# Re-timing of the modulation row-sum schedule (`turn`) across the query, key and value projections of the first layer

A Trainium2 kernel in Tile, reviewed for correctness before it was run.

## The reference

~~~python
import math
import jax, jax.numpy as jnp
from jax import lax
import numpy as np
D_MODEL = 1024
BATCH = 1
SEQ = 1024
DEPTH = 2
GRID_W = 64
CTX_LEN = 256
N_MIXERS = 2
MIXER_ATTN = 0
MIXER_POOL = 1
N_HEADS = 8
HEAD_DIM = 64
V_DIM = 2 * HEAD_DIM
QK_WIDTH = N_HEADS * 2 * HEAD_DIM
V_WIDTH = N_HEADS * V_DIM
ROPE_BASE = 10000.0
ROPE_PAIRS_PER_AXIS = HEAD_DIM // 4
POOL_WINDOWS = (2, 4, 8, 16)
N_POOL_GROUPS = len(POOL_WINDOWS)
POOL_GROUP = D_MODEL // N_POOL_GROUPS
D_FF = -(-8 * D_MODEL // (3 * 256)) * 256
Q_BLOCK = 128
ALPHA = (2.0 * DEPTH) ** 0.25
BETA = (8.0 * DEPTH) ** -0.25
LN_EPS = 1e-5
N_MOD = 6
N_ATTN_LAYERS = (DEPTH + 1) // 2
N_POOL_LAYERS = DEPTH // 2
kernel_name = "hybrid_diffattn_pool_dit_backbone"
def layer_norm(x, g, b):
    xf = x.astype(jnp.float32)
    mu = jnp.mean(xf, axis=-1, keepdims=True)
    var = jnp.mean(jnp.square(xf - mu), axis=-1, keepdims=True)
    return ((xf - mu) * lax.rsqrt(var + LN_EPS) * g + b).astype(x.dtype)
def adaln_params(cond, w_mod, b_mod):
    m = jax.nn.silu(cond) @ w_mod + b_mod
    return jnp.split(m, N_MOD, axis=-1)
def modulate(h, shift, scale):
    return h * (1 + scale) + shift
def axial_rope_tables(rows, dtype):
    row = jnp.repeat(jnp.arange(rows, dtype=jnp.float32), GRID_W)
    col = jnp.tile(jnp.arange(GRID_W, dtype=jnp.float32), rows)
    inv = jnp.power(ROPE_BASE, -jnp.arange(ROPE_PAIRS_PER_AXIS, dtype=jnp.float32) / ROPE_PAIRS_PER_AXIS)
    ang = jnp.concatenate([row[:, None] * inv, col[:, None] * inv], axis=-1)
    cos = jnp.cos(ang)[:, None, None, :].astype(dtype)
    sin = jnp.sin(ang)[:, None, None, :].astype(dtype)
    return cos, sin
def apply_rope(x, cos, sin):
    half = HEAD_DIM // 2
    x1, x2 = x[..., :half], x[..., half:]
    return jnp.concatenate([x1 * cos - x2 * sin, x1 * sin + x2 * cos], axis=-1)
def project_q(h, w_qkv):
    B, S = h.shape[:2]
    return (h @ w_qkv[:, :QK_WIDTH]).reshape(B, S, N_HEADS, 2, HEAD_DIM)
def project_kv(h, w_qkv):
    B, S = h.shape[:2]
    kv = h @ w_qkv[:, QK_WIDTH:]
    k = kv[..., :QK_WIDTH].reshape(B, S, N_HEADS, 2, HEAD_DIM)
    v = kv[..., QK_WIDTH:].reshape(B, S, N_HEADS, V_DIM)
    return k, v
def diff_softmax_mix(q, k, v, lam):
    s = jnp.einsum('bqhmd,bkhmd->bhmqk', q * (HEAD_DIM ** -0.5), k).astype(jnp.float32)
    p = jax.nn.softmax(s, axis=-1)
    a = p[:, :, 0] - lam * p[:, :, 1]
    return jnp.einsum('bhqk,bkhe->bqhe', a.astype(v.dtype), v)
def diff_head_out(o, subln_g, lam_init, w_o):
    B, Q = o.shape[:2]
    of = o.astype(jnp.float32)
    of = of * lax.rsqrt(jnp.mean(of * of, axis=-1, keepdims=True) + LN_EPS) * subln_g * (1.0 - lam_init)
    return of.astype(o.dtype).reshape(B, Q, V_WIDTH) @ w_o
def latent_diff_attention(q_l, k_all, v_all, lam):
    B, S = q_l.shape[:2]
    n_blk = S // Q_BLOCK
    qb = jnp.moveaxis(q_l.reshape(B, n_blk, Q_BLOCK, N_HEADS, 2, HEAD_DIM), 1, 0)
    ob = lax.map(lambda q: diff_softmax_mix(q, k_all, v_all, lam), qb)
    return jnp.moveaxis(ob, 0, 1).reshape(B, S, N_HEADS, V_DIM)
def multiscale_pool(h, w_pool, pool_scale):
    B, S, D = h.shape
    hf = h.astype(jnp.float32)
    cs = jnp.concatenate([jnp.zeros((B, 1, D), jnp.float32), lax.cumsum(hf, axis=1)], axis=1)
    t = jnp.arange(S)
    outs = []
    for g, w in enumerate(POOL_WINDOWS):
        lo = jnp.clip(t - w // 2, 0, S)
        hi = jnp.clip(t + w - w // 2, 0, S)
        cg = cs[..., g * POOL_GROUP:(g + 1) * POOL_GROUP]
        mean = (cg[:, hi] - cg[:, lo]) / (hi - lo).astype(jnp.float32)[None, :, None]
        outs.append(mean - hf[..., g * POOL_GROUP:(g + 1) * POOL_GROUP])
    pooled = jnp.stack(outs, axis=2).astype(h.dtype)
    y = jnp.einsum('bsgi,gio->bsgo', pooled, w_pool).reshape(B, S, D)
    return y * pool_scale
def swiglu(h, w_in, w_out):
    g, u = jnp.split(h @ w_in, 2, axis=-1)
    return (jax.nn.silu(g) * u) @ w_out
def reads_context(layer):
    return (layer % N_MIXERS) == MIXER_ATTN
def setup_inputs(seed: int = 0) -> dict:
    key = jax.random.key(seed)
    ks = jax.random.split(key, 16)
    D = D_MODEL
    f32 = jnp.float32
    return {
        "x": jax.random.normal(ks[0], (BATCH, SEQ, D), f32),
        "c": jax.random.normal(ks[1], (BATCH, D), f32),
        "ctx": jax.random.normal(ks[2], (BATCH, CTX_LEN, D), f32),
        "c_ctx": jax.random.normal(ks[3], (D,), f32),
        "w_mod": jax.random.normal(ks[4], (DEPTH, D, N_MOD * D), f32) * (0.5 * D ** -0.5),
        "b_mod": jax.random.normal(ks[5], (DEPTH, N_MOD * D), f32) * 0.01,
        "ln_g": 1.0 + 0.02 * jax.random.normal(ks[6], (DEPTH, 2, D), f32),
        "ln_b": 0.02 * jax.random.normal(ks[7], (DEPTH, 2, D), f32),
        "attn_w_qkv": jax.random.normal(ks[8], (N_ATTN_LAYERS, D, QK_WIDTH + QK_WIDTH + V_WIDTH), f32) * D ** -0.5,
        "attn_lambda": 0.1 * jax.random.normal(ks[9], (N_ATTN_LAYERS, 4, HEAD_DIM), f32),
        "attn_subln_g": 1.0 + 0.02 * jax.random.normal(ks[10], (N_ATTN_LAYERS, V_DIM), f32),
        "attn_w_o": jax.random.normal(ks[11], (N_ATTN_LAYERS, V_WIDTH, D), f32) * (V_WIDTH ** -0.5 * BETA),
        "pool_w": jax.random.normal(ks[12], (N_POOL_LAYERS, N_POOL_GROUPS, POOL_GROUP, POOL_GROUP), f32) * (POOL_GROUP ** -0.5 * BETA),
        "pool_scale": 0.5 + 0.05 * jax.random.normal(ks[13], (N_POOL_LAYERS, D), f32),
        "ffn_w_in": jax.random.normal(ks[14], (DEPTH, D, 2 * D_FF), f32) * D ** -0.5,
        "ffn_w_out": jax.random.normal(ks[15], (DEPTH, D_FF, D), f32) * (D_FF ** -0.5 * BETA),
    }
def reference(x, c, ctx, c_ctx, w_mod, b_mod, ln_g, ln_b, attn_w_qkv, attn_lambda, attn_subln_g,
              attn_w_o, pool_w, pool_scale, ffn_w_in, ffn_w_out):
    n_lat = x.shape[1]
    rows = n_lat // GRID_W
    cos, sin = axial_rope_tables(rows, x.dtype)
    h_ctx = ctx
    for i in range(DEPTH):
        mixer = i % N_MIXERS
        ctx_later = any(reads_context(j) for j in range(i + 1, DEPTH))
        sh1, sc1, g1, sh2, sc2, g2 = adaln_params(c[:, None, :], w_mod[i], b_mod[i])
        csh1, csc1, cg1, csh2, csc2, cg2 = adaln_params(c_ctx, w_mod[i], b_mod[i])
        hx = modulate(x, sh1, sc1)
        hc = modulate(h_ctx, csh1, csc1)
        if mixer == MIXER_ATTN:
            a = i // N_MIXERS
            lam_init = 0.8 - 0.6 * math.exp(-0.3 * i)
            lp = attn_lambda[a].astype(jnp.float32)
            lam = jnp.exp(jnp.sum(lp[0] * lp[1])) - jnp.exp(jnp.sum(lp[2] * lp[3])) + lam_init
            w_qkv = attn_w_qkv[a]
            k_c, v_c = project_kv(hc, w_qkv)
            q_l = apply_rope(project_q(hx, w_qkv), cos, sin)
            k_l, v_l = project_kv(hx, w_qkv)
            k_l = apply_rope(k_l, cos, sin)
            k_all = jnp.concatenate([k_c, k_l], axis=1)
            v_all = jnp.concatenate([v_c, v_l], axis=1)
            y_lat = diff_head_out(latent_diff_attention(q_l, k_all, v_all, lam),
                                  attn_subln_g[a], lam_init, attn_w_o[a])
            if ctx_later:
                q_c = project_q(hc, w_qkv)
                y_ctx = diff_head_out(diff_softmax_mix(q_c, k_c, v_c, lam),
                                      attn_subln_g[a], lam_init, attn_w_o[a])
        else:
            p = i // N_MIXERS
            y_lat = multiscale_pool(hx, pool_w[p], pool_scale[p])
            if ctx_later:
                y_ctx = multiscale_pool(hc, pool_w[p], pool_scale[p])
        x = layer_norm(ALPHA * x + g1 * y_lat, ln_g[i, 0], ln_b[i, 0])
        x = layer_norm(ALPHA * x + g2 * swiglu(modulate(x, sh2, sc2), ffn_w_in[i], ffn_w_out[i]),
                       ln_g[i, 1], ln_b[i, 1])
        if ctx_later:
            h_ctx = layer_norm(ALPHA * h_ctx + cg1 * y_ctx, ln_g[i, 0], ln_b[i, 0])
            h_ctx = layer_norm(ALPHA * h_ctx + cg2 * swiglu(modulate(h_ctx, csh2, csc2), ffn_w_in[i], ffn_w_out[i]),
                               ln_g[i, 1], ln_b[i, 1])
    return x
_drawn_inputs = setup_inputs
def setup_inputs(seed=0):
    import zlib
    import numpy as np
    out = dict(_drawn_inputs(seed))
    spreads = {}
    factors = {'ctx': 5.329, 'b_mod': 8.0, 'attn_lambda': 8.0, 'attn_subln_g': 33.722, 'pool_scale': 8.0}
    for name, (base, spread) in spreads.items():
        noise = np.random.default_rng([zlib.crc32(name.encode()), seed]).standard_normal(out[name].shape)
        drawn = base * np.exp(spread * noise) if base else spread * noise
        out[name] = __import__('jax').numpy.asarray(drawn.astype(out[name].dtype))
    for name, factor in factors.items():
        out[name] = (out[name] * factor).astype(out[name].dtype)
    return out
~~~

## The kernel before

This version passed the check below.

Parts that the change does not touch are left out, as marked.

~~~python
import math
from contextlib import ExitStack
import numpy as np
import concourse.bass as bass
import concourse.tile as tile
from concourse import mybir
from concourse.masks import make_identity
from concourse._compat import with_exitstack
F32 = mybir.dt.float32
F32R = mybir.dt.float32r
AF = mybir.ActivationFunctionType
ALU = mybir.AluOpType
AX = mybir.AxisListType
PSUM = bass.MemoryType.PSUM
DRAM = bass.MemoryType.DRAM
P = 128
D = 1024
KT = D // P
T = 1024
CTX = 256
TA = T + CTX
NH = 8
HD = 64
NTT = TA // P
FF = 2816
NFF = FF // P
DEPTH = 2
ALPHA = (2.0 * DEPTH) ** 0.25
EPS = 1e-5
LAM_INIT = 0.8 - 0.6 * math.exp(0.0)
QSCALE = HD ** -0.5
WINDOWS = (2, 4, 8, 16)
GRID_W = 64
ROPE_BASE = 10000.0
RAW, AOP, CT, QD = 6, 3, 8, 4
EDGE = 160
@with_exitstack
def backbone(ctx: ExitStack, tc: tile.TileContext, a: dict, out: bass.AP):
    nc = tc.nc
    V, S, G, PE, SP = nc.vector, nc.scalar, nc.gpsimd, nc.tensor, nc.sync
    const = ctx.enter_context(tc.tile_pool(name="const", bufs=1))
    def ctile(shape, name, dt=F32):
        return const.tile(shape, dt, name=name, tag=name)
# ... lines 44 to 62 left out
    modv = [ctile([P, 48], f"modv{l}") for l in range(2)]
    def small_loads(pool):
        lamv = pool.tile([P, 4, HD], F32, name="lamv", tag="lamv")
        SP.dma_start(lng, a["lng"])
        SP.dma_start(lnb, a["lnb"])
        SP.dma_start(subg, a["subg"])
        SP.dma_start(pscale, a["pscale"])
        SP.dma_start(lamv, a["lam"].partition_broadcast(P))
        prod = pool.tile([P, 2, HD], F32, name="lamprod", tag="lamprod")
        V.tensor_tensor(prod[:, 0, :], lamv[:, 0, :], lamv[:, 1, :], ALU.mult)
        V.tensor_tensor(prod[:, 1, :], lamv[:, 2, :], lamv[:, 3, :], ALU.mult)
        ls = ctile([P, 2], "lamsum")
        V.reduce_sum(ls, prod, axis=AX.X)
        le = ctile([P, 2], "lamexp")
        S.activation(le, ls, AF.Exp)
        V.scalar_tensor_tensor(neglam, le[:, 1:2], -LAM_INIT, le[:, 0:1], ALU.add, ALU.subtract)
    dram = ctx.enter_context(tc.tile_pool(name="dram", bufs=1, space=DRAM))
    q_d = [dram.tile([4, 2, 2, 32, T], F32, name=f"q_d{g}", tag=f"q_d{g}") for g in range(4)]
    k_d = [dram.tile([4, 2, 2, 32, TA], F32, name=f"k_d{g}", tag=f"k_d{g}") for g in range(4)]
    v_d = [dram.tile([4, P, NTT, P], F32, name=f"v_d{g}", tag=f"v_d{g}") for g in range(2)]
    def gemv_half(pool, psum, pstag, l, b, tags, bufs, wpool):
        acc = pool.tile([P, 512], F32, name="gacc", tag=tags[0], bufs=bufs[0])
        for k2 in range(KT // 2):
            wt = wpool.tile([P, 2, 512], F32, name="gw", tag=tags[1], bufs=bufs[1])
            SP.dma_start(wt, a["w_mod"][l, k2 * 2 * P:(k2 + 1) * 2 * P, b * 512:(b + 1) * 512]
                         .rearrange("(k p) f -> p k f", p=P))
            for i in range(2):
                k = 2 * k2 + i
                if k == 0:
                    V.tensor_scalar(acc, wt[:, i, :], sc_sb[:, 0, 0:1], None, ALU.mult)
                else:
                    V.scalar_tensor_tensor(acc, wt[:, i, :], sc_sb[:, k, 0:1], acc, ALU.mult, ALU.add)
        pg = psum.tile([P, 4, P], F32, name="pg", tag=pstag)
        for i in range(4):
            PE.matmul(pg[:, i, :], lhsT=acc[:, i * P:(i + 1) * P], rhs=ones_f, start=True, stop=True)
        V.tensor_tensor(modv[l][:, b * 4:(b + 1) * 4], pg[:, :, 0], bmod[:, l, b * 4:(b + 1) * 4], ALU.add)
    with ExitStack() as actx:
        pe = actx.enter_context(tc.tile_pool(name="pe", bufs=1, reuse_waits="tile"))
        pw = actx.enter_context(tc.tile_pool(name="pw", bufs=1, reuse_waits="tile"))
        pt_ = actx.enter_context(tc.tile_pool(name="pt", bufs=1, reuse_waits="tile"))
        pa = actx.enter_context(tc.tile_pool(name="pa", bufs=1, reuse_waits="tile"))
        psA = actx.enter_context(tc.tile_pool(name="psA", bufs=8, reuse_waits="tile", space=PSUM))
        def split_w(shape, src, scale=None):
            wr = pe.tile(shape, F32, name="wr", tag="wr", bufs=2)
            SP.dma_start(wr, src)
            wh = pw.tile(shape, F32R, name="wh", tag="wh", bufs=6)
            wl = pw.tile(shape, F32R, name="wl", tag="wl", bufs=6)
            if scale is None:
                S.copy(wh, wr)
                sub_hi(wl, wr, wh)
            else:
                S.activation(wh, wr, AF.Copy, scale=scale)
                flat = "p a b -> p (a b)"
                V.scalar_tensor_tensor(wl.rearrange(flat), wr.rearrange(flat), scale,
                                       wh.bitcast(F32).rearrange(flat), ALU.mult, ALU.subtract)
            return wh, wl
        def weights_v(g):
            parts = []
            for k2 in range(KT // 2):
                wh, wl = split_w([P, 2, 512], a["w_v"][g, :, 2 * k2:2 * k2 + 2, :])
                parts += [(wh[:, 0, :], wl[:, 0, :]), (wh[:, 1, :], wl[:, 1, :])]
            return parts
        def project_v(g, parts):
            for tt in list(range(2, NTT)) + [0, 1]:
                turn()
                ts_ = slice(tt * P, (tt + 1) * P)
                ps = psA.tile([P, 512], F32, name="mm", tag="mm")
                for k in range(KT):
                    wh, wl = parts[k]
                    PE.matmul(ps, lhsT=hT_hi[:, k, ts_], rhs=wh, start=(k == 0), stop=False)
                    PE.matmul(ps, lhsT=hT_hi[:, k, ts_], rhs=wl, start=False, stop=False)
                    PE.matmul(ps, lhsT=hT_lo[:, k, ts_], rhs=wh, start=False, stop=(k == KT - 1))
                vt = pa.tile([P, 4, P], F32, name="vt", tag="vt", bufs=3)
                S.copy(vt, ps.rearrange("p (h e) -> p h e", e=P))
                S.dma_start(v_d[g][:, :, tt].rearrange("h p e -> p h e"), vt)
        def mm3(ps, w, k, t0, n):
            wh, wl = w
            hi, lo = hT_hi[:, k, t0:t0 + n], hT_lo[:, k, t0:t0 + n]
            PE.matmul(ps[:, 0:n], lhsT=wh[:, k, :], rhs=hi, start=(k == 0), stop=False)
            PE.matmul(ps[:, 0:n], lhsT=wh[:, k, :], rhs=lo, start=False, stop=False)
            PE.matmul(ps[:, 0:n], lhsT=wl[:, k, :], rhs=hi, start=False, stop=(k == KT - 1))
        def weights_qk(kind, g):
            return [split_w([P, KT, P], a["w_qk"][kind, g, s], QSCALE if kind == 0 else None) for s in range(2)]
        def finish_qk(kind, g, t0, n, pp):
            dst = (q_d, k_d)[kind][g]
            ot = pe.tile([P, 2, 2, 512], F32R, name="ot", tag="ot", bufs=2)
            for s in range(2):
                hi, lo = ot[:, 0, s, 0:n], ot[:, 1, s, 0:n]
                if t0 < CTX:
                    S.copy(hi, pp[s][:, 0:n])
                    sub_hi(lo, pp[s][:, 0:n], hi)
                    continue
                cs = slice(t0 - CTX, t0 - CTX + n)
                ta = pe.tile([P, 512], F32, name="ta", tag="ta", bufs=2)
                tb = pe.tile([P, 512], F32, name="tb", tag="tb", bufs=2)
                V.tensor_tensor(ta, pp[s], cosT[:, cs], ALU.mult)
                V.tensor_tensor(tb, pp[1 - s], sinT[:, cs], ALU.mult)
                G.tensor_tensor(ta, ta, tb, ALU.subtract if s == 0 else ALU.add)
                S.copy(hi, ta)
                G.tensor_tensor(lo, ta, hi.bitcast(F32), ALU.subtract)
            tsl = slice(t0 - (CTX if kind == 0 else 0), t0 - (CTX if kind == 0 else 0) + n)
            for m in range(4):
                S.dma_start(dst[m, :, :, :, tsl].rearrange("s f d t -> d s f t"),
                            ot[m * 32:(m + 1) * 32, :, :, 0:n].bitcast(F32))
        SPANS = [(CTX, 512), (CTX + 512, 512), (0, CTX)]
        def project_qk(kind, g, spans, w):
            for (t0, n) in spans:
                pp = []
                for s in range(2):
                    ps = psA.tile([P, 512], F32, name="mm", tag="mm")
                    for k in range(KT):
                        mm3(ps, w[s], k, t0, n)
                    pp.append(ps)
                    turn()
                finish_qk(kind, g, t0, n, pp)
        def modulated(k, xk, sc, sh, t0, n):
            S.activation(xk, xk, AF.Identity, scale=sc, bias=sh)
            S.copy(hT_hi[:, k, t0:t0 + n], xk)
            G.tensor_tensor(hT_lo[:, k, t0:t0 + n], xk, hT_hi[:, k, t0:t0 + n].bitcast(F32), ALU.subtract)
        hT_hi = pt_.tile([P, KT, TA], F32R, name="hT_hi", tag="hT_hi")
        hT_lo = pt_.tile([P, KT, TA], F32R, name="hT_lo", tag="hT_lo")
        banks = [[psA.tile([P, 512], F32, name="mm", tag="mm") for _ in range(2)] for _ in range(3)]
        def modulate_latents(k):
            wm = pe.tile([P, KT, 256], F32, name="wm", tag="ot", bufs=2)
            if k == 0:
                for i in range(0, KT, 2):
                    SP.dma_start(wm[:, i:i + 2], a["w_mod0"][k, :, i:i + 2])
            else:
                SP.dma_start(wm, a["w_mod0"][k])
            xk = pa.tile([P, T], F32, name="xk", tag="xk", bufs=2)
            SP.dma_start(xk, a["xT"][k * P:(k + 1) * P, :])
            if k == 0:
                SP.dma_start(bmod, a["bmod"])
            acc = pa.tile([P, 2, 256], F32, name="acc", tag="gacc", bufs=2)
            for i in range(KT):
                if i < 2:
                    V.tensor_scalar(acc[:, i, :], wm[:, i, :], sc_sb[:, i, 0:1], None, ALU.mult)
                else:
                    V.scalar_tensor_tensor(acc[:, i % 2, :], wm[:, i, :], sc_sb[:, i, 0:1], acc[:, i % 2, :],
                                           ALU.mult, ALU.add)
            pm = psA.tile([P, 2, P], F32, name="pm", tag="mm")
            for i in range(2):
                for j in range(2):
                    PE.matmul(pm[:, i, :], lhsT=acc[:, j, i * P:(i + 1) * P], rhs=ones_f, start=(j == 0), stop=(j == 1))
            sh, sc = modv[0][:, k:k + 1], modv[0][:, 8 + k:9 + k]
            V.tensor_tensor(sh, pm[:, 0, 0:1], bmod[:, 0, k:k + 1], ALU.add)
            V.scalar_tensor_tensor(sc, pm[:, 1, 0:1], 1.0, bmod[:, 0, 8 + k:9 + k], ALU.add, ALU.add)
            modulated(k, xk, sc, sh, CTX, T)
        for k in range(KT + 2):
            if k < KT:
                modulate_latents(k)
            if k == 1:
                wk = weights_qk(1, 0)
                wq = weights_qk(0, 0)
                first = [(1, wk, 0), (1, wk, 1), (0, wq, 0)]
            if k == KT - 1:
                cosT = pe.tile([P, T], F32, name="cosT", tag="cosT")
                sinT = pe.tile([P, T], F32, name="sinT", tag="sinT")
                SP.dma_start(cosT, a["cosT"])
                SP.dma_start(sinT, a["sinT"])
                w1 = weights_qk(0, 1)
            if k >= 2:
                for (kind, w, c), pp in zip(first, banks):
                    for s in range(2):
                        mm3(pp[s], w[s], k - 2, *SPANS[c])
        for (kind, w, c), pp in zip(first, banks):
            finish_qk(kind, 0, *SPANS[c], pp)
        cx = []
        def load_context():
            for k2 in range(2):
                cx.append(pa.tile([P, 4, CTX], F32, name="xk", tag="xk", bufs=2))
                SP.dma_start(cx[-1], a["ctxT"][k2 * 512:(k2 + 1) * 512, :].rearrange("(k p) t -> p k t", p=P))
        def context():
            V.tensor_scalar(modx[:, 8:16], modx[:, 8:16], 1.0, None, ALU.add)
            for k2 in range(2):
                xk = cx[k2]
                for k in range(4 * k2, 4 * k2 + 4):
                    modulated(k, xk[:, k % 4, :], modx[:, 8 + k:9 + k], modx[:, k:k + 1], 0, CTX)
        GWL = 3
        turns = [(b, k2, 1) for b in range(4) for k2 in range(4)] + [(b, k2, 0) for b in range(4, 12) for k2 in range(4)]
        loaded, todo, summed = [], [], []
        def load_rows():
            if len(loaded) < len(turns):
                b, k2, _ = turns[len(loaded)]
                loaded.append(pa.tile([P, 2, 512], F32, name="gw", tag="gw", bufs=GWL + 1))
                SP.dma_start(loaded[-1], a["w_mod"][0, k2 * 2 * P:(k2 + 1) * 2 * P, b * 512:(b + 1) * 512]
                             .rearrange("(k p) f -> p k f", p=P))
        def sum_rows():
            acc, b, j = todo.pop()
            pg = psA.tile([P, 4, P], F32, name="pg", tag="mm")
            for i in range(4):
                PE.matmul(pg[:, i, :], lhsT=acc[:, i * P:(i + 1) * P], rhs=ones_f, start=True, stop=True)
            summed.append((calls[0] + (1 if j and b == 3 else 3), pg, b, j))
        def vector():
            _, pg, b, j = summed.pop(0)
            V.tensor_tensor((modx if j else modv[0])[:, b * 4:(b + 1) * 4], pg[:, :, 0], bmod[:, 0, b * 4:(b + 1) * 4], ALU.add)
            if j and b == 3:
                context()
        done, calls = [0], [0]
        accs = [None]
        quiet = [0]
        def turn():
            if quiet[0]:
                quiet[0] -= 1
                return
            calls[0] += 1
            if summed and summed[0][0] <= calls[0]:
                vector()
            if todo:
                sum_rows()
            if done[0] == 12 and not cx:
                load_context()
            if done[0] == len(turns):
                return
            b, k2, j = turns[done[0]]
            load_rows()
            wt = loaded[done[0]]
            for i in range(2):
                k = 2 * k2 + i
                if k == 0:
                    accs[0] = pa.tile([P, 512], F32, name="gacc", tag="gacc", bufs=2)
                    V.tensor_scalar(accs[0], wt[:, i, :], sc_sb[:, 0, j:j + 1], None, ALU.mult)
                else:
                    V.scalar_tensor_tensor(accs[0], wt[:, i, :], sc_sb[:, k, j:j + 1], accs[0], ALU.mult, ALU.add)
            if k2 == 3:
                todo.append((accs[0], b, j))
            done[0] += 1
        steps = [(0, 0, SPANS[1:2])] + [(0, g, SPANS[0:2]) for g in range(1, 4)] + [(2, 0, None), (1, 0, SPANS[2:])]
        steps += [(1, g, SPANS) for g in range(1, 4)] + [(2, 1, None)]
        for _ in range(GWL):
            load_rows()
        def weights(kind, g):
            return weights_v(g) if kind == 2 else weights_qk(kind, g)
        w = wq
        for si, (kind, g, spans) in enumerate(steps):
            nxt = None
            if si + 1 < len(steps):
                nxt = w1 if si == 0 else weights(*steps[si + 1][0:2])
            if si == 1:
                small_loads(pa)
            if si == 3:
                quiet[0] = 2
            if kind == 2:
                project_v(g, w)
            else:
                project_qk(kind, g, spans, w)
            w = nxt
        assert not todo and done[0] == len(turns)
        while summed:
            vector()
    edge = ctx.enter_context(tc.tile_pool(name="edge", bufs=1, side="right"))
    edge.tile([P, EDGE // 4], F32, name="edge", tag="edge")
    phh = ctx.enter_context(tc.tile_pool(name="phh", bufs=1, side="right", reuse_waits="tile"))
    pwt = ctx.enter_context(tc.tile_pool(name="pwt", bufs=1, side="right", reuse_waits="tile"))
    def raw(shape):
        return pwt.tile(shape, F32, name="raw", tag="raw", bufs=RAW)
    def parts(hi, lo, src, eng=None):
        S.copy(hi, src)
        (eng or V).tensor_tensor(lo, src, hi.bitcast(F32), ALU.subtract)
    def form(src):
        t = pwt.tile([P, 2, 4, P], F32R, name="aop", tag="aop", bufs=AOP)
        parts(t[:, 0], t[:, 1], src)
        return t
    def raw_o(d):
        wr = raw([P, KT, P])
        SP.dma_start(wr, a["w_o"][d])
        return wr
    sg = ctile([P, 1], "sg")
    V.tensor_scalar(sg, subg, 1.0 - LAM_INIT, None, ALU.mult)
    on = [[phh.tile([P, NH, 512], F32R, name=f"on{t}", tag=t) for t in ts] for ts in (("H0", "H1"), ("H3", "H4"))]
    with ExitStack() as bctx:
        pq = bctx.enter_context(tc.tile_pool(name="pq", bufs=1, reuse_waits="tile"))
        pb = bctx.enter_context(tc.tile_pool(name="pb", bufs=1, reuse_waits="tile"))
        psB = bctx.enter_context(tc.tile_pool(name="psB", bufs=1, space=PSUM, reuse_waits="tile"))
        def misc(shape):
            return psB.tile(shape, F32, name="misc", tag="misc", bufs=2)
        class Tile:
            def __init__(self, h, t, kk, qd, vv):
                self.h, self.t, self.kk, self.qd, self.vv = h, t, kk, qd, vv
                self.e, self.sm = [None, None], [None, None]
            def score(self, m):
                ps = psB.tile([P, 1536], F32, name=f"s{m}", tag=f"s{m}")
                q0 = (self.t % 4) * P
                for (lo_, hi_) in ((0, 512), (512, 1024), (1024, 1280)):
                    for s in range(2):
                        PE.matmul(ps[:, lo_:hi_], lhsT=self.qd[:, m, s, q0:q0 + P], rhs=self.kk[:, m, lo_:hi_],
                                  start=(s == 0), stop=(s == 1))
                mx = pb.tile([P, 1], F32, name="mx", tag="mx", bufs=4)
                V.tensor_reduce(mx, ps[:, 0:TA], axis=AX.X, op=ALU.max, negate=True)
                sm = pb.tile([P, 1], F32, name=f"sm{m}", tag=f"sm{m}", bufs=4)
                e = pb.tile([P, TA], F32, name=f"e{m}", tag=f"e{m}", bufs=3)
                S.activation(e, ps[:, 0:TA], AF.Exp, bias=mx, accum_out=sm)
                V.reciprocal(sm, sm)
                if m == 0:
                    G.tensor_scalar(e, e, sm, 1.0, ALU.mult, ALU.mult)
                else:
                    V.tensor_scalar(sm, sm, neglam, None, ALU.mult)
                self.e[m], self.sm[m] = e, sm
            def combine(self):
                V.scalar_tensor_tensor(self.e[0], self.e[1], self.sm[1], self.e[0], ALU.mult, ALU.add)
            def transpose(self, kbs):
                if kbs[0] == 0:
                    self.at = pb.tile([P, NTT, P], F32, name="at", tag="at", bufs=3)
                for kb in kbs:
                    n = min(4, NTT - kb)
                    pt = misc([P, 4, P])
                    for j in range(n):
                        PE.transpose(pt[:, j, :], self.e[0][:, (kb + j) * P:(kb + j + 1) * P], ident)
                    S.copy(self.at[:, kb:kb + n, :], pt[:, 0:n, :])
            def values(self):
                av = misc([P, P])
                for kb in range(NTT):
                    PE.matmul(av, lhsT=self.at[:, kb, :], rhs=self.vv[:, kb, :], start=(kb == 0), stop=(kb == NTT - 1))
                sq = pb.tile([P, P], F32, name="sq", tag="sq", bufs=2)
                rs = pb.tile([P, 1], F32, name="rs", tag="rs", bufs=2)
                self.o = pb.tile([P, P], F32, name="o", tag="o", bufs=6)
                V.tensor_copy(self.o, av)
                S.activation(sq, self.o, AF.Square, accum_out=rs)
                G.tensor_scalar(rs, rs, 1.0 / P, EPS, ALU.mult, ALU.add)
                G.tensor_tensor(rs, rs, mhalf[:, 0:1], ALU.pow)
                G.tensor_scalar(self.o, self.o, rs, 1.0, ALU.mult, ALU.mult)
        def gather(tiles):
            h, c = tiles[0].h, tiles[0].t // 4
            pt = misc([P, 512])
            for i, t in enumerate(tiles):
                PE.transpose(pt[:, i * P:(i + 1) * P], t.o, ident)
            hi, lo = on[c][0][:, h, :], on[c][1][:, h, :]
            S.activation(hi, pt, AF.Copy, scale=sg)
            V.scalar_tensor_tensor(lo, pt, sg, hi.bitcast(F32), ALU.mult, ALU.subtract)
        seq = []
        def step(i):
            n = len(seq)
            if i < n:
                seq[i].score(0)
            if 2 <= i <= n + 1:
                seq[i - 2].transpose((0,))
            if 3 <= i <= n + 2:
                seq[i - 3].values()
            if i >= 7 and (i - 7) % 4 == 0:
                gather(seq[i - 7:i - 3])
            if 1 <= i <= n:
                seq[i - 1].combine()
            if i < n:
                seq[i].score(1)
            if 2 <= i <= n + 1:
                seq[i - 2].transpose((4, 8))
        for h in range(NH):
            g, hl = h // 2, h % 2
            kk = pq.tile([P, 2, TA], F32R, name="kk", tag="kk", bufs=2)
            SP.dma_start(kk.bitcast(F32), k_d[g][2 * hl:2 * hl + 2].rearrange("m s f d t -> (s f d) m t"))
            qds = []
            for c in range(2):
                qd = pq.tile([P, 2, 2, 512], F32R, name="qd", tag="qd", bufs=3)
                for m in range(2):
                    for r in range(2):
                        SP.dma_start(qd[r * 64:(r + 1) * 64, m].bitcast(F32),
                                     q_d[g][2 * hl + m, :, :, :, c * 512:(c + 1) * 512]
                                     .rearrange("s f d t -> (f d) s t"))
                qds.append(qd)
                if c == 0:
                    vv = pq.tile([P, NTT, P], F32, name="vv", tag="vv", bufs=2)
                    SP.dma_start(vv, v_d[h // 4][h % 4])
            for t in range(8):
                seq.append(Tile(h, t, kk, qds[t // 4], vv))
                step(len(seq) - 1)
        wo_raw = [raw_o(d) for d in range(RAW)]
        wo_form = [form(wo_raw[0][:, 4 * q:4 * q + 4]) for q in range(2)]
        for i in range(len(seq), len(seq) + 4):
            step(i)
    pz = ctx.enter_context(tc.tile_pool(name="pz", bufs=1, side="right", reuse_waits="tile"))
    phx = ctx.enter_context(tc.tile_pool(name="phx", bufs=1, side="right", reuse_waits="tile"))
    pf = ctx.enter_context(tc.tile_pool(name="pf", bufs=1, reuse_waits="tile"))
    psM = ctx.enter_context(tc.tile_pool(name="psM", bufs=4, space=PSUM, reuse_waits="tile"))
    psL = ctx.enter_context(tc.tile_pool(name="psL", bufs=4, space=PSUM, reuse_waits="tile"))
    def bank():
        return psM.tile([P, 512], F32, name="mm", tag="mm")
    def lbank():
        return psL.tile([P, 512], F32, name="ln", tag="ln")
    zT = pz.tile([P, KT, T], F32, name="zT", tag="zT")
    chunk = [slice(0, 512), slice(512, 1024)]
    def ct():
        return pf.tile([P, 512], F32, name="ct", tag="ct", bufs=CT)
    def s1():
        return pf.tile([P, 512], F32, name="s1", tag="s1", bufs=2)
    def quad(dt=F32R):
        return pf.tile([P, 2, 512], dt, name="quad", tag="quad", bufs=QD)
    def row_tile():
        return pf.tile([P, D], F32, name="xn", tag="quad", bufs=QD)
    def ln_rows(t, dst):
        t0 = t * P
        st = pf.tile([P, 2, 6], F32, name="st", tag="st", bufs=4)
        pp = []
        for hf in range(2):
            p_ = lbank()
            for j in range(4):
                PE.transpose(p_[:, j * P:(j + 1) * P], zT[:, hf * 4 + j, t0:t0 + P], ident)
            V.bn_stats(st[:, hf, :], p_)
            pp.append(p_)
        mv = pf.tile([P, 2], F32, name="mv", tag="mv", bufs=4)
        V.bn_aggr(mv, st.rearrange("p a b -> p (a b)"))
        V.tensor_scalar(mv[:, 1:2], mv[:, 1:2], EPS / (ALPHA * ALPHA), None, ALU.add)
        G.tensor_tensor(mv[:, 1:2], mv[:, 1:2], mhalf[:, 0:1], ALU.pow)
        nb = pf.tile([P, 1], F32, name="nb", tag="nb", bufs=4)
        V.scalar_tensor_tensor(nb, mv[:, 0:1], -1.0, mv[:, 1:2], ALU.mult, ALU.mult)
        for hf in range(2):
            S.activation(dst[:, hf * 512:(hf + 1) * 512], pp[hf], AF.Identity, bias=nb, scale=mv[:, 1:2])
    def h_form(s):
        tag = ("H0", "H1", "x0", "H3", "H4", "x1", "x2")[s]
        return (phx if tag[0] == "x" else phh).tile([P, KT, 512], F32R, name=f"H{s}", tag=tag)
    def rows_of(t0, t1):
        rows = []
        for t in range(t0, t1):
            rows.append(row_tile())
            ln_rows(t, rows[-1])
        return rows
    def features(rows, k):
        p_ = lbank()
        for t, r in enumerate(rows):
            PE.transpose(p_[:, t * P:(t + 1) * P], r[:, k * P:(k + 1) * P], ident)
        return p_[:, 0:len(rows) * P]
    def to_x(k, cs, li, p_):
        S.activation(zT[:, k, cs], p_, AF.Identity, bias=lnb[:, li, k:k + 1], scale=lng[:, li, k:k + 1])
    def modulated(dst, k, p_, M):
        gm, bm = M
        S.activation(dst, p_, AF.Identity, bias=bm[:, k:k + 1], scale=gm[:, k:k + 1])
    def put(H, i, s, t, eng=None):
        parts(H[s][:, i, :], H[s][:, 4 + i, :], t, eng)
    def forms_first(li, M, H, rows, ks):
        if not H:
            H += [h_form(0), h_form(1), phx.tile([P, KT, 512], F32, name="h", tag="x0"), None, None, None, None]
        for k in ks:
            p_ = features(rows, k)
            modulated(H[2][:, k, :], k, p_, M)
            to_x(k, chunk[0], li, p_)
            put(H, k % 4, k // 4, H[2][:, k, :], G)
    def forms_second(li, M, H):
        rows = rows_of(4, 8)
        H[3] = phh.tile([P, KT, 512], F32, name="hB", tag="H3")
        H[5:7] = [h_form(s) for s in range(5, 7)]
        for i in range(4):
            for k in (i, i + 4):
                p_ = features(rows, k)
# ... lines 505 to 546 left out
    def mm3(p_, wh, wl, xh, xl, first, last):
        PE.matmul(p_, lhsT=wh, rhs=xh, start=first, stop=False)
        PE.matmul(p_, lhsT=wh, rhs=xl, start=False, stop=False)
        PE.matmul(p_, lhsT=wl, rhs=xh, start=False, stop=last)
    class Made:
        def __init__(self, l, early):
            self.l, self.r, self.s1 = l, [], []
            self.forms = {}
            places = [phx.tile([P, 4, 2, 4, P], F32R, name="made", tag=t) for t in ("x2", "x1")[:1 + early]]
# ... lines 556 to 597 left out
    H = []
# ... lines 599 to 611 left out
    def ffn(l, gate, li, M, H, made, beside=None, after=None):
        class Half:
# ... lines 614 to 669 left out
            def result(self, q, p_, add, o, sg=None):
# ... lines 671 to 677 left out
                V.tensor_tensor(o, o, sg, ALU.mult)
                return o if q == 0 and not self.sg else self.at(o)
            @staticmethod
            def at(o):
# ... lines 682 to 684 left out
        def outp(d, cs, terms):
            p_ = bank()
            n = cs.stop - cs.start
            for t, (ws, at, ts) in enumerate(terms):
                w = ws[d // 2]
                for j in range(2):
                    e = 2 * (d % 2) + j
                    mm3(p_[:, 0:n], w[:, 0, e], w[:, 1, e], at[j][:, 0, ts], at[j][:, 1, ts],
                        t == 0 and j == 0, t == len(terms) - 1 and j == 1)
            accumulate(d, cs, p_[:, 0:n], gate)
        def out_raw(g, hf):
# ... lines 696 to 698 left out
        def out_weights(g, pool, tag):
            w = pool.tile([P, 4, 2, 4, P], F32R, name="wl", tag=tag)
# ... lines 701 to 706 left out
        for g in range(G2):
            last = g == G2 - 1
            sg = []
            if g == 0 or last:
# ... lines 711 to 715 left out
                if last:
                    keep = phh.tile([P, 2, 2, 512], F32R, name="keep", tag="H0")
# ... lines 718 to 784 left out
    def ln_to_pool(t0, t1):
        for t in range(t0, t1):
            if t % 4 == 0:
                xr[t // 4] = phh.tile([P, 4, D], F32, name=f"xr{t // 4}", tag=("H4", "H3")[t // 4])
# ... lines 789 to 800 left out
    NT = T // P
    zero_r = pf.tile([P, 512], F32R, name="zero_r", tag="gacc", bufs=1)
    V.memset(zero_r.bitcast(F32), 0.0)
    def pool_group(t0, n, g):
        wr = raw([P, 2, 256])
        SP.dma_start(wr, a["pool_w"][g].rearrange("(i p) o -> p i o", p=P))
        pt = phx.tile([P, 6, 512], F32R, name="pt", tag=f"x{g % 3 if t0 == 0 else 1}")
# ... lines 808 to 814 left out
        for i in range(2):
# ... lines 816 to 818 left out
            pd = bank()[:, 0:n]
            PE.matmul(pd, lhsT=zero_r[:, 0:P], rhs=zero_r[:, 0:n], start=True, stop=False)
            tiles = [t for t in range(own[0] - 1, own[-1] + 2) if 0 <= t < NT]
            for n_, t in enumerate(tiles):
# ... lines 823 to 825 left out
                PE.matmul(pd[:, lo_ - t0:hi_ - t0], lhsT=xr[t // 4][:, t % 4, ks],
                          rhs=band[:, kind, lo_ - t * P + 8:hi_ - t * P + 8],
                          start=False, stop=(n_ == len(tiles) - 1))
            S.activation(ph[:, i, :], pd, AF.Copy, scale=A1[:, k:k + 1])
            V.scalar_tensor_tensor(pl_[:, i, :], pd, A1[:, k:k + 1], ph[:, i, :].bitcast(F32),
# ... lines 831 to 837 left out
    H = []
# ... lines 839 to 842 left out
    rows = rows_of(0, 4)
    made = Made(1, False)
    for g in range(4):
        pool_group(512, 512, g)
# ... lines 847 to 849 left out
    def last_norm(t0, t1):
        if t0 == 0:
            gb.append(phh.tile([P, 2, D], F32, name="gb", tag="H3"))
            SP.dma_start(gb[0], a["lnlast"].partition_broadcast(P))
        if t0 % 4 == 0:
            xo.append(phx.tile([P, 4, D], F32, name="xo", tag=("x2", "x0")[t0 // 4]))
# ... lines 856 to 864 left out
def _rope_tables():
# ... lines 866 to 868 left out
    col = np.tile(np.arange(GRID_W, dtype=np.float32), rows)
    inv = np.power(np.float32(ROPE_BASE), -np.arange(pairs, dtype=np.float32) / np.float32(pairs)).astype(np.float32)
    ang = np.concatenate([row[:, None] * inv, col[:, None] * inv], axis=-1)
    return [np.ascontiguousarray(np.tile(f(ang).T, (4, 1)), np.float32) for f in (np.cos, np.sin)]
# ... lines 873 to 886 left out
def kernel(**inputs):
# ... lines 888 to 919 left out
    }
    nc = _bacc.Bacc("TRN2", target_bir_lowering=False, num_devices=1, dynamic_dma_scratch_size=1024)
    aps = {n: nc.dram_tensor(f"in_{n}", v.shape, mybir.dt.from_np(v.dtype), kind="ExternalInput").ap()
           for n, v in arrays.items()}
    o = nc.dram_tensor("out_0", (T, D), F32, kind="ExternalOutput").ap()
# ... lines 925 to 929 left out
~~~

## The change

The modulation vectors for context and latents are built piecewise by `turn()`, interleaved with the projection matmuls so that their loads and vector work hide behind TensorE. The change spreads the skipped turns evenly, one in each of the steps 1, 2 and 3, instead of two in step 3. To make up for the extra skipped turn, the last value projection runs two row pieces per turn until all 48 pieces are done. The modulation is then complete well before the last projection ends.

~~~diff
--- before.py
+++ after.py
@@ -259,9 +259,9 @@
             if j and b == 3:
                 context()
         done, calls = [0], [0]
         accs = [None]
-        quiet = [0]
+        quiet, twice = [0], [False]
         def turn():
             if quiet[0]:
                 quiet[0] -= 1
                 return
@@ -286,8 +286,10 @@
                     V.scalar_tensor_tensor(accs[0], wt[:, i, :], sc_sb[:, k, j:j + 1], accs[0], ALU.mult, ALU.add)
             if k2 == 3:
                 todo.append((accs[0], b, j))
             done[0] += 1
+            if twice[0] and k2 % 2 == 0:
+                turn()
         steps = [(0, 0, SPANS[1:2])] + [(0, g, SPANS[0:2]) for g in range(1, 4)] + [(2, 0, None), (1, 0, SPANS[2:])]
         steps += [(1, g, SPANS) for g in range(1, 4)] + [(2, 1, None)]
         for _ in range(GWL):
             load_rows()
@@ -299,10 +301,11 @@
             if si + 1 < len(steps):
                 nxt = w1 if si == 0 else weights(*steps[si + 1][0:2])
             if si == 1:
                 small_loads(pa)
-            if si == 3:
-                quiet[0] = 2
+            if si in (1, 2, 3):
+                quiet[0] = 1
+            twice[0] = si == len(steps) - 1
             if kind == 2:
                 project_v(g, w)
             else:
                 project_qk(kind, g, spans, w)
~~~

## The check

The check is the build for the chip, then a run in the instruction-level simulator with its race detector on. The run must end, and the outputs must be finite and agree with the reference within bounds. The ways it can end:

A. it passes
B. a data race: two accesses to the same memory (SBUF, PSUM or DRAM) that nothing orders, a PSUM bank conflict among them
C. a semaphore race: a wait that different increments can meet, or an increment or clear that is not ordered with a wait and can change what the wait sees
D. deadlock or hang: instructions wait on each other for ever, whether the build finds the cycle, the simulator stops, or the run times out
E. NaN or inf turns up in an output or on the way
F. wrong values: finite, but they differ from the reference by more than the check allows
G. a read of memory that was never written or still holds another tile's data, or an access out of bounds
H. the build refuses the kernel: no space, an operand or instruction that the hardware rules do not allow, or a check of the builder such as low-precision accumulation
I. the chip stops the program with an error

## The review, before the run

The change moves work in the trace. It adds no tile, operand or instruction kind. The risk is a count that no longer closes, a read of context columns traced before their write, or a tag that runs out of slots.

**Turn budget.** `turns` has 16 + 32 = 48 entries. Calls to `turn()` from the steps are 2, then 4 + 4 + 4, then 10, 2, 6 + 6 + 6 and 10. Each of steps 1 to 3 loses one call, because `quiet[0] = 1` is used up by that step's first call. `done` is therefore 2, 5, 8, 11 after steps 0 to 3, 21 after step 4, 23 after step 5 and 41 after step 8. Until then `calls[0]` equals `done[0]`.

**Last step with `twice`.** Index 41 is b=10, k2=1.
- tt=2: call 42, k2=1, no nested call.
- tt=3: call 43, k2=2, then nested call 44, k2=3, which fills `todo`. Call 44 also drains b=9, whose deadline is 44.
- tt=4: call 45 sums b=10 (deadline 48) and starts b=11 with k2=0. Nested call 46 does k2=1.
- tt=5: call 47 does k2=2. Nested call 48 drains b=10, does k2=3 and makes `done` 48.
- tt=6: call 49 sums b=11 (deadline 52) and returns at `done[0] == len(turns)`.
- tt=9: call 52 drains b=11.

The line `assert not todo and done[0] == len(turns)` holds. The nested call tests the outer call's local `k2`, so its depth is one; after k2=3 nothing recurses.

**Context columns (least trusted place).** `context()` must be traced before `project_v` reads columns 0 to 255, at tt=0 and 1, which come last in `list(range(2, NTT)) + [0, 1]`.
- Index 15 (b=3, k2=3) is processed at call 16, which is tt=6.
- `sum_rows` runs at call 17 (tt=7), with deadline 18 because `1 if j and b == 3`.
- `vector()` and `context()` run at call 18 (tt=8).

`turn()` stands before the matmuls of each tt, so tt=9 still lies between the write and the first context read. The previous version had it one tile earlier. The older entries of `summed` are gone by then: b=0 drains at call 8, b=1 at 12, b=2 at 16. All 16 columns of `modx` are written before `context()` uses them.

**Context load.** `if done[0] == 12 and not cx` is true at entry to call 13 (tt=3), five calls before use. `done` passes 12 without a nested call, so the equality test cannot be skipped. The two `xk` slots belonged to latents consumed long before.

**`gw`, 4 slots.** Each turn loads index `done + 3` before reading index `done`. The slot reused is that of index `done - 1`, whose VectorE reads are already traced. In the nested call that is the piece the outer call has just read, so the load waits on VectorE. `load_rows` stops at 48.

**`gacc`, 2 slots.** A new accumulator starts only at k2=0, always after `sum_rows()` has consumed the previous one. At call 45, `sum_rows` for b=10 precedes the first write of b=11. `todo` never holds two.

**PSUM tag `mm`, 8 banks.** At most one `pg` waits at a time, for example summed at 45 and drained at 48, beside one or two projection banks. Nested calls only shorten its life in tiles.

**Deadlock.** Every slot reused has its former accesses earlier in trace order. In the work of `turn()`, VectorE waits on earlier row loads and earlier `pg` matmuls; TensorE waits on earlier accumulators and on the earlier readers of a reused `mm` slot. No backward edge appears. The weight slots `wh` and `wl` (6 each) are allocated in the same order as before.

**Races and semaphores.** Tile derives all waits from tile accesses, and no hand-written wait changes.

**Numerics.** The order of `k2` within each accumulator is the same, with the same multipliers and the same `pg` matmuls. `modv[0]` columns 16 to 47 complete by tt=9, and `while summed` remains as a backstop.

**Python scope.** `quiet` and `twice` are lists closed over by `turn()` and are set before any call.

What remains is an unforeseen effect of the new order on the scheduler.

A 0.94, B 0.01, C 0.01, D 0.015, E 0.003, F 0.01, G 0.007, H 0.004, I 0.001

Forecast: A

## The result

The version passed the check.

## An earlier try

An earlier version of this change read memory that it had not written, or went out of bounds:

~~~text
RuntimeError: Attempt to read data for sbuf tensor hT_hi_107 (id: 20) accessed memory that's uninitialized
~~~

From that version to this one:

~~~diff
--- before.py
+++ after.py
@@ -297,19 +297,19 @@
             return weights_v(g) if kind == 2 else weights_qk(kind, g)
         w = wq
         for si, (kind, g, spans) in enumerate(steps):
             nxt = None
             if si + 1 < len(steps):
                 nxt = w1 if si == 0 else weights(*steps[si + 1][0:2])
             if si == 1:
                 small_loads(pa)
             if si in (1, 2, 3):
-                quiet[0] = 2
+                quiet[0] = 1
             twice[0] = si == len(steps) - 1
             if kind == 2:
                 project_v(g, w)
             else:
                 project_qk(kind, g, spans, w)
             w = nxt
         assert not todo and done[0] == len(turns)
         while summed:
             vector()
~~~

## Which parts matter

Each of these was run through the same check:

- the change without its part at lines 290 to 290 (from `steps = [(0, 0, SPANS[1:2])] + [(0, g, SPANS[0:2]) for g in range(1, 4`) of the kernel before: passed the check
- the change without its part at lines 303 to 304 (from `if si == 3:`) of the kernel before: passed the check

## Why

The riskiest place was the context block of `hT_hi` and `hT_lo`, columns 0 to 255. It is written only by `context()`, called from `vector()` under `if j and b == 3:`. Its first reader is `project_v` in step 4, whose last two tiles are tt=0 and tt=1 of `list(range(2, NTT)) + [0, 1]`. Tile makes a read wait for a write that stands earlier in the code. A read that stands before the write has nothing to wait for.

**The count.** Steps 0 to 3 make 2, 4, 4 and 4 calls of `turn()`, and three calls are skipped, so `done[0]` is 11 when step 4 starts.
- The last context piece (index 15) is processed by counted call 16, at tt=6.
- `sum_rows()` follows at call 17, tt=7, with deadline 18 from `1 if j and b == 3 else 3`.
- `context()` is traced at call 18, tt=8. `turn()` stands before each tile's matmuls, and tt=9 still lies between the write and the first context read.

**The earlier try decides this.** With `quiet[0] = 2` in each of steps 1, 2 and 3, six calls were skipped and step 4 began with `done[0]` at 8. Index 15 then falls at tt=9, the row sum at tt=0 and `context()` at tt=1. The matmuls of tt=0 read columns 0 to 127 before any traced write, which agrees with "accessed memory that's uninitialized" on `hT_hi_107`. The message names the tensor but no column; the columns come from the count. Changing 2 to 1 was the whole difference to the version that passed. By the same count, four or five skipped calls would still be in time and six is the first number that fails. Four and five were not run.

**The 48 pieces.** Before the last step `done[0]` is 41, and the last `project_v` makes ten direct calls for seven pieces. With nested calls, piece 47 is done at tt=5, its row sum is traced at tt=6, and the result is added at tt=9. Without the nested call, piece 47 falls at tt=8 and its row sum at tt=9. Its deadline is then not reached inside the step, and `while summed:` drains it. The run without the line-290 part passed. So `if twice[0] and k2 % 2 == 0:` is not needed for correctness; it moves work earlier.

**The nested call itself.** A piece with odd `k2` starts no further call, and a nested piece always has odd `k2`, so the depth is one. `done[0] += 1` precedes the nested call, so no piece is taken twice. A new accumulator starts only at `k2 == 0`, after `if todo:` has summed the previous one, so the `gacc` tag's two slots suffice and `todo` holds at most one entry. Each call that takes a piece loads one `gw` tile while any remain and consumes one, keeping at most three ahead in four slots; a reused slot's readers are already traced.

**Numbers.** The pieces keep their order within each accumulator, so the arithmetic is unchanged.

**Not settled.** The run without the part at lines 303 to 304 passed, but it restores the old `quiet[0] = 2` in step 3. It also appears to leave `twice` False, since the line that sets it stands in the same part; it then says nothing about the nested call. The nested call with the old skips was not run. No timing is shown, so any gain in speed is open.

## On a chip

No chip run is shown, so the pass leaves open whether the new placement of the row sums costs or saves time there. The Trainium skill's page "SBUF — State Buffer" says that a VectorE instruction with two SBUF inputs, as the `scalar_tensor_tensor` steps of the row accumulation are, contends with a GpSimd instruction that reads SBUF. How much that matters in this schedule is not shown.

## The review in hindsight

The review was right. The step that decided it was counting the calls per step until `context()` landed at tt=8, ahead of tt=0. It also named this place as the one that deserves the least trust, which is where the earlier try broke.

Two small flaws remain. It gave the position and the tile that lies between, but not the number of skips that would reverse the order: by the count, five skipped calls would still be in time and six would not, which is what separates `quiet[0] = 1` from `quiet[0] = 2` in three steps. Its sentence "The nested call tests the outer call's local `k2`, so its depth is one" is loosely argued. The depth is one because the nested piece has an odd `k2`, so its own test of `k2 % 2 == 0` fails.

## What to carry to other kernels

When work is interleaved through a counter and the change skips or doubles some ticks, count the ticks up to the write itself, including any ticks of delay after the last piece (here one for the row sum and one for its deadline), and compare that with the first reader in code order. Then work out how many more skips would reverse the two: here three pass, and the earlier try with six read unwritten columns. A final assertion that all pieces were done does not protect a reader in the middle, so check the two separately.
